# A change to a kernel

A Trainium2 kernel in raw Bass. Each change is traced through the code before it is run; then its result is given, and at the end why.

## The inputs

From the reference program:

~~~python
D_MODEL = 1024
BATCH = 1
SEQ = 1024
DEPTH = 2
GRID_W = 64
CTX_LEN = 256
CHUNK = 128
A_HEADS = 4
A_HEAD_DIM = 128
A_W = A_HEADS * A_HEAD_DIM
B_GROUPS = 4
B_GROUP_DIM = 128
B_W = B_GROUPS * B_GROUP_DIM
AB_IN = 3 * A_W + 2 * B_W
AB_OUT = A_W + B_W
C_HEADS = 16
C_KV_HEADS = 4
C_GROUP = C_HEADS // C_KV_HEADS
C_HEAD_DIM = 64
C_Q_W = C_HEADS * C_HEAD_DIM
C_KV_W = C_KV_HEADS * C_HEAD_DIM
C_IN = 2 * C_Q_W + 2 * C_KV_W
WINDOW = 128
Q_BLOCK = 128
ROPE_BASE = 10000.0
NORM_EPS = 1e-6
NEG_INF = -1e30
N_EVEN = (DEPTH + 1) // 2
N_ODD = DEPTH // 2
DEPTH_2 = 1
D_MIX = D_MODEL
ATTN_WIDTH = D_MIX // 2
HEAD_DIM = 64
N_HEADS = ATTN_WIDTH // HEAD_DIM
CONV_WIDTH = D_MIX - ATTN_WIDTH
CONV_GROUPS = CONV_WIDTH // HEAD_DIM
CONV_K = 31
D_IN = 3 * ATTN_WIDTH + N_HEADS + 2 * CONV_WIDTH
D_FF = int(math.ceil((8 * D_MODEL / 3) / 256) * 256)
N_MOD = 6
EPS = 1e-6
_drawn_inputs = setup_inputs
def setup_inputs(seed=0):
    out = dict(first_inputs(seed))
    for name, value in second_inputs(seed + 1).items():
        if name != "x":
            out[name + "_2"] = value
    return out
def setup_inputs(seed=0):
    import zlib
    import numpy as np
    out = dict(_drawn_inputs(seed))
    spreads = {}
    factors = {'ctx': 4.029,
     'norm_g': 7.674,
     'ada_b': 2.875,
     'v_norm_g': 8.0,
     'spatial_b': 8.0,
     'sink_logit': 8.0,
     'final_g': 2.745,
     'conv_b_2': 40.727,
     'conv_ln_g_2': 16.024,
     'conv_ln_b_2': 64.0,
     'mix_pre_g_2': 3.199,
     'mix_post_g_2': 10.475,
     'ffn_pre_g_2': 3.107,
     'ffn_post_g_2': 12.303,
     'ada_b_2': 3.614}
    for name, (base, spread) in spreads.items():
        noise = np.random.default_rng([zlib.crc32(name.encode()), seed]).standard_normal(out[name].shape)
        drawn = base * np.exp(spread * noise) if base else spread * noise
        out[name] = __import__('jax').numpy.asarray(drawn.astype(out[name].dtype))
    for name, factor in factors.items():
        out[name] = (out[name] * factor).astype(out[name].dtype)
    return out
~~~

## The kernel

This version passes the check below. Parts that the changes do not touch are left out, as marked.

~~~python
import math
from contextlib import ExitStack
import numpy as np
import concourse.bass as bass
from concourse import mybir
F32 = mybir.dt.float32
F32R = mybir.dt.float32r
ALU = mybir.AluOpType
ACT = mybir.ActivationFunctionType
AX = mybir.AxisListType
P = 128
D = 1024
KT = D // P
T = 1024
C = 256
HALF = 512
# ... lines 17 to 21 left out
TAPS = 31
# ... lines 23 to 32 left out
WSLOTS, RSLOTS = 8, 4
# ... lines 34 to 75 left out
def plan():
    tl, slots = [], []
    def slot(kind, src, job):
        slots.append((kind, src, job))
        return len(slots) - 1
    def lin(name, layer, group, part, ws, kts=KT, kind="lin", mid=None, last=False, h="H", **kw):
        tl.append(dict(kind=kind, name=name, layer=layer, group=group, part=part, ws=ws, kts=kts,
                       mid=mid, last=last, h=h, **kw))
    def weights(layer, group, kts=KT):
        return [slot("split", (layer, group, k), None) for k in range(kts)]
    def ev(kind, name, **kw):
        tl.append(dict(kind=kind, name=name, **kw))
    def ada_beside(*vs):
        return [(v, k, x, slot("raw", ("ada", v, k, x), None)) for v in vs for k in range(KT) for x in range(2)]
    def adav(v, n):
        ws = [slot("raw", ("ada", v, k, n), None) for k in range(KT)]
# ... lines 92 to 173 left out
    for g, p in ((0, "h0"), (1, "h0"), (0, "h1"), (0, "c"), (1, "h1"), (1, "c")):
# ... lines 175 to 180 left out
        lin(("abo", g, p), "abo", g, p, w[g], last=p != "h1", midk=7 if p == "c" else 5,
            mid={(0, "h0"): ("adac", 4, 1), (0, "h1"): ("stat", 1, "h0"), (1, "c"): ("stat", 1, "h1")}.get((g, p)))
# ... lines 183 to 194 left out
        tiles = [(v, k, x, slot("raw", ("ada", v, k, x), None)) for k in range(4 * half, 4 * half + 4) for x in range(2)]
        ev("adapool", ("adapool", v, half), ada=tiles, after=("H", "apply", 1, "c", KT - 1))
    ada_pool(6, 0)
    for p in x3:
        lin(("kv", p), "c", "kv", p, w, last=p == "c", kind="kv",
            mid=("stat", 1, "c") if p == "h0" else None)
# ... lines 201 to 206 left out
    for g in range(2):
# ... lines 208 to 212 left out
        for p in x2:
            mid = {(1, "h0"): ("adac", 5, 0), (1, "h1"): ("adac", 5, 1)}.get((g, p))
# ... lines 215 to 219 left out
            if early:
                mid = ("adac", early, None)
# ... lines 222 to 235 left out
    for p in x2:
        for g in (0, 1):
# ... lines 238 to 242 left out
            lin(("co", g, p), "co", g, p, w, last=True, midk=4,
                mid=("adac", late, None) if late else ("stat", 2, "h0"))
            if late:
                ev("adapost", ("adapost", late, None), v=late, n=None)
# ... lines 247 to 249 left out
    for name, p in (("cv", "h0"), ("cg", "h0"), ("cv", "h1"), ("cg", "h1")):
        if (name, p) == ("cv", "h1"):
# ... lines 252 to 267 stand in the diff
    for name in ("q2", "k2", "v2"):
        w = weights("b2", name)
        for p in x2:
            if (name, p) == ("v2", "h1"):
                ev("csum", "csum")
                ev("cmean", ("cmean", "x"))
            else:
                i = SPLITS.index((name, p))
                ev("conv", ("conv", i), i=i)
            lin((name, p), "b2", name, p, w, last=p == "h1", kind="tok" if name == "v2" else "lin", midk=3,
                mid=("cmean", "x") if (name, p) == ("v2", "h1") else None)
# ... lines 279 to 286 left out
    def stats(n, p, mid=False):
# ... lines 288 to 292 left out
    for g, p in ((0, "h0"), (1, "h0"), (0, "h1"), (1, "h1")):
# ... lines 294 to 300 left out
        lin(("wo", g, p), "wo", g, p, w, last=True, midk=(1, 3)[g],
            mid={(0, "h1"): ("stat", 3, "h0"), (1, "h1"): ("stat", 4, "h0")}.get((g, p)))
# ... lines 303 to 308 left out
    def hidden(ch, p, w, last=True, **kw):
        lin(("fi", ch, p), "fi", ch, p, w, last=last, **kw)
    def hidden_out(ch, p, w, last=True, gs=(0, 1)):
# ... lines 312 to 323 left out
    ws = [out_weights(0), out_weights(1)]
# ... lines 325 to 358 left out
def program(nc, a, marks, old):
    TL, SLOTS = plan()
    ctx = ExitStack()
    with ctx:
        slab = ctx.enter_context(nc.sbuf_tensor("slab", [P, 212000 // 4], F32))
        base = [None]
        def at(name, shape, dt, off):
            return nc.alloc_sbuf_tensor_at(name, [P] + shape, dt, offset=BASE + off)
        BASE = 16512
        HREG, WREG, XREG = 0, 81920, 122880
# ... lines 369 to 372 left out
        XRAW = at("XRAW", [10, D], F32, HREG)
        WH, WL = at("WH", [WSLOTS, HALF], F32R, WREG), at("WL", [WSLOTS, HALF], F32R, WREG + 16384)
        RAW = at("RAW", [RSLOTS, HALF], F32, WREG + 32768)
        EARLY = [at("EARLY0", [16, HALF], F32, WREG), at("EARLY1", [16, HALF], F32, HREG + 40960)]
        XX, XC = at("XX", [KT, T], F32, XREG), at("XC", [KT, C], F32, XREG + 32768)
        o = [MREG + 32768]
        def small(name, shape, dt=F32):
            n = 4 * int(np.prod(shape))
            t = at(name, shape, dt, o[0])
            o[0] += -(-n // 32) * 32
            return t
        TM = [small(f"TM{i}", [HALF]) for i in range(3)]
        SUM, RST = small("SUM", [HALF]), small("RST", [HALF])
# ... lines 386 to 388 left out
        ATMP = [at(f"ATMP{x}", [HALF], F32, o_) for x, o_ in enumerate((HREG + 57408, MREG + 20480, XREG + 32768))]
# ... lines 390 to 399 left out
        CS = small("CS", [KT, 4])
# ... lines 401 to 430 left out
        CA = at("CA", [4, T], F32, XREG)
# ... lines 432 to 453 left out
        OUTS = [at(f"OUTS{b}", [2048], F32, HREG + 8192 * b) for b in range(2)]
        Y = at("Y", [KT, T], F32, M)
        LR = [at(f"LR{b}", [KT, HALF], F32, (HREG + 65536, M + 16384)[b]) for b in range(2)]
        PS = ctx.enter_context(nc.psum_tensor("PS", [P, 8, HALF], F32))
# ... lines 458 to 469 left out
        def did(semaphore, *names, by=1):
            counts[semaphore.name] = counts.get(semaphore.name, 0) + by
            for n in names:
                marks[n] = (semaphore, counts[semaphore.name])
        def so_far(semaphore):
            return counts[semaphore.name]
        def upto(*name):
            return of(*name)[1]
        def of(*name):
            name = name[0] if len(name) == 1 else name
            if not old:
                return products_done, 1
            s, v = old[name]
            return semaphores[s.name], v
# ... lines 484 to 487 left out
        products_done, scalar_done = sem("products_done"), sem("scalar_done")
        vector_done, gpsimd_done = sem("vector_done"), sem("gpsimd_done")
        rows_loaded, x_loaded, tables_loaded = sem("rows_loaded"), sem("x_loaded"), sem("tables_loaded")
        late_loaded, spilled, cum_stored = sem("late_loaded"), sem("spilled"), sem("cum_stored")
        raw_loaded = [sem(f"raw_loaded{r}") for r in range(RSLOTS)]
# ... lines 493 to 576 left out
        TB = {w: {x: n for n, x in enumerate(TILES[w])} for w in "cf"}
# ... lines 578 to 583 left out
        def step_at(u, at, steps):
            z = (u - at) // 4
            return z if (u - at) % 4 == 0 and 0 <= z < steps else None
        def key_blocks(z):
            return list(range(1 if z % 8 in (0, 7) else 0, 5))
        splits = [n for n, x in enumerate(SLOTS) if x[0] == "split"]
        WPOS = {n: i % WSLOTS for i, n in enumerate(splits)}
        WPREV = {n: splits[i - WSLOTS] for i, n in enumerate(splits) if i >= WSLOTS}
# ... lines 592 to 598 stand in the diff
            if e["kind"] in ("attc", "attf") or (e["kind"] == "conv" and e["i"] == -3):
                order.append((e["name"], e))
            if e["kind"] == "csum":
                order.append(("conv_over", e))
        setof, prev, lastin = {}, {}, {0: None, 1: None}
        cur, only = 0, None
        for name, e in order:
            if e["kind"] == "conv":
                setof["conv"], only = cur, 1 - cur
                prev["conv"] = [lastin[cur]]
# ... lines 609 to 635 left out
        def bank(name, b, n=HALF, p0=0, p1=P):
            return PS[p0:p1, 4 * setof[name] + b, 0:n]
        def hs(part, k, lo):
            off, n = PARTS[part]
            if part == "c":
                return (HCL if lo else HCH)[:, k, :]
            return (HXL if lo else HXH)[:, k, off:off + n]
# ... lines 643 to 675 left out
        def _(sp):
# ... lines 677 to 822 left out
            for n, (kind, src, _) in enumerate(SLOTS):
                beside(n)
# ... lines 825 to 831 stand in the diff
                if l == "ada":
                    v, n2 = g, src[3]
                    m, c0 = (a["ada_w"][v // 3], (v % 3) * D) if v < 6 else (a["ada_w_2"][0], (v - 6) * D)
                    s = [m[rows, c0 + n2 * HALF:c0 + (n2 + 1) * HALF]]
                elif l == "ab":
                    c0 = ("u", "v", "ga", "xb", "gb").index(g) * HALF
                    s = [a["w_in_ab"][0][rows, c0:c0 + HALF]]
# ... lines 839 to 842 left out
                elif l == "wo":
                    s = [a["w_o_2"][0][rows, g * HALF:(g + 1) * HALF]]
                elif l == "c":
                    c0 = 1024 if g == "kv" else (0 if g[0] == "q" else 1536) + g[1] * HALF
                    s = [a["w_in_c"][0][rows, c0:c0 + HALF]]
# ... lines 848 to 853 stand in the diff
                elif l == "fo":
                    ch, gg = g
# ... lines 856 to 859 left out
                for i, x in enumerate(s):
                    sp.dma_start(dst[:, i * wd:(i + 1) * wd], x).then_inc(raw_loaded[r], 16)
                    did(raw_loaded[r], ("raw", n), by=16)
        @block.gpsimd
        def _(pool):
# ... lines 865 to 871 stand in the diff
                else:
                    pool.wait_ge(products_done, upto("job", ("ada", 0)))
                sw = WPOS[n]
                g.tensor_scalar(WH[:, sw, 0:m], RAW[:, r, 0:m], 1.0, 0.0, ALU.mult, ALU.add).then_inc(gpsimd_done, 1)
                did(gpsimd_done, ("whi", n))
                pool.wait_ge(gpsimd_done, so_far(gpsimd_done))
                g.tensor_tensor(WL[:, sw, 0:m], RAW[:, r, 0:m], WH[:, sw, 0:m].bitcast(F32), ALU.subtract).then_inc(gpsimd_done, 1)
                did(gpsimd_done, ("w", n), ("rawfree", n))
            done = [0]
            def split_until(n):
                while done[0] < min(n, len(SLOTS)):
# ... lines 883 to 893 left out
            def ada_tile(v, k, x, n):
                acc, cond = ada_acc(v, None, x)[:, :], CS[:, k, 2:3] if v >= 6 else CS[:, k, 0:1]
                pool.wait_ge(raw_loaded[n % RSLOTS], upto("raw", n))
                if k == 0:
                    g.tensor_scalar(acc, RAW[:, n % RSLOTS, :], cond, 0.0, ALU.mult, ALU.add).then_inc(gpsimd_done, 1)
# ... lines 899 to 906 left out
            for e in TL:
                if e["kind"] == "conv":
                    ahead = sorted({x["ws"][-1] for x in TL[TL.index(e):] if x.get("ws")})
                    split_until(ahead[0] + 1)
                    for x, t_ in CONV_TAPS[slice(*CONV_SHARES.get(e["i"], (0, 0)))]:
# ... lines 912 to 918 left out
                        dst = CA[:, 3, x * HALF:(x + 1) * HALF] if t_ == TAPS - 1 else ACC3[:, x, :]
# ... lines 920 to 973 left out
        def _(pe):
            mm = nc.tensor.matmul
            def three(out, wh, wl, xh, xl, first, last, group=True):
                kw = {} if group else {"skip_group_check": True}
                mm(out, wh, xh, start=first, stop=False, **kw)
                mm(out, wh, xl, start=False, stop=False, **kw)
                return mm(out, wl, xh, start=False, stop=last, **kw)
            def stat(name, n, part):
# ... lines 982 to 984 left out
                for job_before in prev[name]:
                    pe.wait_ge(*of("free", job_before))
# ... lines 987 to 994 left out
            def conv_sums(name):
                for job_before in prev[name]:
                    pe.wait_ge(*of("free", job_before))
# ... lines 998 to 1002 left out
            def ada_sums(name, v, n):
                for job_before in prev[name]:
                    pe.wait_ge(*of("free", job_before))
                for x in range(2):
                    pe.wait_ge(*of("ada_acc", v, n, KT - 1, x))
                    for j in range(4):
                        c0 = 2 * (4 * n + j) + x if n is not None else 2 * (4 * x + j)
                        ins = mm(bank(name, 0)[:, c0:c0 + 1], ada_acc(v, n, x)[:, j * P:(j + 1) * P], ONF[:, 0:1],
# ... lines 1011 to 1020 stand in the diff
                if kind not in ("attc", "attf", "stat") and not by_bank:
                    for job_before in prev[name]:
                        pe.wait_ge(*of("free", job_before))
                if kind == "params":
                    pe.wait_ge(rows_loaded, upto("rows"))
                    for b in range(3):
                        nr = (P, 64, 124)[b]
                        ins = nc.tensor.transpose(PS[:, 0, b * P:b * P + nr], PROW[0:nr, b, :], IDF[0:nr, 0:nr])
# ... lines 1029 to 1038 left out
                elif kind == "ada":
                    pe.wait_ge(scalar_done, upto("cs"))
                    cond = 0 if e["v"] < 6 else 2
                    for i in range(16):
                        k, b = i // 2, i % 2
                        if i % 4 == 0:
                            pe.wait_ge(*of("early", e["v"], i // 4))
# ... lines 1046 to 1067 left out
                elif kind in ("lin", "tok", "kv"):
# ... lines 1069 to 1071 left out
                    for k in range(kts):
                        sw = WPOS[e["ws"][k]]
                        pe.wait_ge(gpsimd_done, upto("w", e["ws"][k]))
                        if e["h"] == "H":
                            pe.wait_ge(vector_done, upto("H", mk[0], mk[1], part, k))
                            xh, xl = hs(part, k, 0), hs(part, k, 1)
# ... lines 1078 to 1081 left out
                        if kind == "lin":
                            for j in range(4):
                                if f and by_bank:
# ... lines 1085 to 1096 stand in the diff
                                ins = three(bank(name, j, n), WH[:, sw, ws], WL[:, sw, ws], xh, xl, f, l)
                            for tb in range(n // P):
                                ts = slice(tb * P, (tb + 1) * P)
                                o_ = bank(name, 2 + tb // 2)[:, (tb % 2) * 256:(tb % 2) * 256 + 256]
                                ins = three(o_, xh[:, ts], xl[:, ts], WH[:, sw, 256:512], WL[:, sw, 256:512],
                                            f and tb % 2 == 0, l, group=False)
                        nm = []
# ... lines 1104 to 1113 stand in the diff
                            elif e["mid"][0] == "cmean":
                                conv_sums(e["mid"])
                            else:
                                stat(e["mid"], e["mid"][1], e["mid"][2])
                elif kind == "chan":
                    part, half = e["part"], e["half"]
                    pe.wait_ge(vector_done, upto("xbs", "c") if part == "c" else upto("signal", half // 2))
# ... lines 1121 to 1130 left out
                elif kind == "spat":
                    part = e["part"]
                    pe.wait_ge(vector_done, upto("small_split"))
                    for tb in range(PARTS[part][1] // P):
                        pe.wait_ge(vector_done, upto("vn", part, tb))
                        for h in range(4):
                            c_ = slice(h * P, (h + 1) * P)
# ... lines 1138 to 1141 left out
                elif kind == "dft":
                    for x, r in enumerate((e["odd"], e["odd"] + 2)):
                        for q in range(2):
                            for i in range(2):
# ... lines 1146 to 1149 left out
                                for cs in range(2):
                                    w_ = slice(cs * 256, cs * 256 + 256)
                                    for b in range(2):
                                        c0 = (2 * b + q) * 256 + cs * P
                                        dst = bank(name, 2 * x + b)[:, q * 256:q * 256 + 256]
                                        ins = three(dst, HXH[:, hk, c0:c0 + P], HXL[:, hk, c0:c0 + P],
                                                    WH[:, WPOS[n], w_], WL[:, WPOS[n], w_], i + cs == 0, i + cs == 2)
                                if q == 1:
                                    ins.then_inc(products_done, 1)
                                    did(products_done, ("used", n), ("job", name), ("dftr", r))
                elif kind == "dftc":
                    pe.wait_ge(vector_done, upto("AB", 9))
                    hc = [x[:, :, :].rearrange("p k c -> p (k c)") for x in (HCH, HCL)]
                    for kt in range(2):
                        n = e["ws"][kt]
                        pe.wait_ge(gpsimd_done, upto("w", n))
                        for cs in range(2):
                            w_ = slice(cs * 256, cs * 256 + 256)
                            for g in range(4):
# ... lines 1169 to 1184 stand in the diff
                    conv_sums(name)
                elif kind == "out":
                    off = PARTS[e["part"]][0] + e["half"] * 256
# ... lines 1188 to 1194 left out
                elif kind == "attc":
                    for job_before in prev[name]:
                        pe.wait_ge(*of("free", job_before))
                    pe.wait_ge(vector_done, upto("nsk"))
                    tiles = spread("c")
                    for u in range(max(tiles) + PV_LAG["c"] + 1):
# ... lines 1201 to 1225 left out
                        for z, ti in tiles.get(u - PV_LAG["c"], []):
# ... lines 1227 to 1229 left out
                            last = ti == tile_count(z, "c") - 1
# ... lines 1231 to 1247 left out
                elif kind == "attf":
# ... lines 1249 to 1252 left out
                    for u in range(max(tiles) + PV_LAG["f"] + 1):
# ... lines 1254 to 1274 left out
                        for z, j in tiles.get(u - PV_LAG["f"], []):
                            tb, hd, G = TB["f"][z, j], z // 2, z % 2
                            c0 = max(0, j - 4 * G) * P
                            last = j == 4 * G + 3
# ... lines 1279 to 1299 left out
        def _(act):
# ... lines 1301 to 1323 left out
            def weights_high2(z, j):
                tb, c0 = TB["f"][z, j], max(0, j - 4 * (z % 2)) * P
# ... lines 1326 to 1370 left out
            for e in TL:
# ... lines 1372 to 1431 left out
                elif kind in ("stat", "statpost"):
                    n = e["n"]
                    w = PARTS[part][1]
                    nm = ("stat", n, part)
# ... lines 1436 to 1473 left out
                elif kind == "reload":
                    n = e["n"]
                    if n == 0:
                        act.wait_ge(vector_done, upto("H", "ysplit", 0, "c", 7))
                        act.wait_ge(scalar_done, so_far(scalar_done))
                        act.dma_start(XC[:, :, :], XCD).then_inc(x_loaded, 16)
                        did(x_loaded, ("reload", n), by=16)
# ... lines 1481 to 1485 left out
                        act.wait_ge(spilled, upto("ust"))
                    act.dma_start(XX[:, :, :], XR).then_inc(x_loaded, 16)
# ... lines 1488 to 1494 stand in the diff
                        A(XX[:, 4:8, 0:HALF], PS[:, 4 * setof[name]:4 * setof[name] + 4, :], ACT.Copy).then_inc(scalar_done, 1)
                        did(scalar_done, "xb0", ("free", name))
                    elif layer == "ab" and group == "xb" and part == "h1":
                        pass
                    elif layer == "ab" and group == "xb":
# ... lines 1500 to 1503 left out
                    elif layer == "ab" and group in ("u", "gb"):
                        act.wait_ge(spilled, upto("spill", 0))
                        act.wait_ge(vector_done, upto("H", "apply", 0, "c" if part == "c" else "h1", 7))
# ... lines 1507 to 1510 left out
                        dst = XC[:, k0:k0 + 4, :] if part == "c" else XX[:, k0:k0 + 4, off:off + w]
                        A(dst, src, f).then_inc(scalar_done, 1)
                        did(scalar_done, (group, part), ("free", name))
                    elif layer == "ab" and group == "ga":
                        for j in range(4):
                            for use_before in tm_before(name, j):
                                act.wait_ge(*of("tm", use_before))
# ... lines 1518 to 1529 left out
                    elif layer == "c" and group == "kv":
                        per = 1 if part == "c" else 2
                        for j in range(2):
                            for use_before in tm_before(name, per * j):
                                act.wait_ge(*of("tm", use_before))
# ... lines 1535 to 1542 left out
                        for j in range(2):
# ... lines 1544 to 1548 left out
                            c0 = T if part == "c" else off
                            A(KS[0:64, 2 * j, c0:c0 + w], src[0:64, :], ACT.Copy).then_inc(scalar_done, 1)
                            did(scalar_done, ("khi", part, j, 0))
                            A(KS[64:P, 2 * j + 1, c0:c0 + w], src[64:P, :], ACT.Copy).then_inc(scalar_done, 1)
                            did(scalar_done, ("khi", part, j, 1))
                    elif layer == "c":
                        if group[0] == "q":
# ... lines 1556 to 1561 stand in the diff
                                    high_q(name, j - 1)
                                if j > 1:
                                    store_q(name, j - 2, 1)
                            high_q(name, 3)
                            store_q(name, 2, 1)
                            store_q(name, 3, 1)
                        else:
# ... lines 1569 to 1574 stand in the diff
                                act.dma_start(GD[:, group[1] * 4 + j, off:off + w],
                                              tm(name, j)).then_inc(stage_free[TMAT[(name, j)] % 3], 16)
                                did(stage_free[TMAT[(name, j)] % 3], ("tm", (name, j)), by=16)
                    elif layer == "b2":
                        if group == "cv":
# ... lines 1580 to 1591 stand in the diff
                            at_ = SPLITS.index(name)
# ... lines 1593 to 1598 stand in the diff
                            for j in range(4):
                                act.wait_ge(scalar_done, upto("shi", name, j))
                                act.dma_start(split_home(group, off, j, 0), SPH[j][:, :].bitcast(F32) if group != "v2" else
                                              SPH[j][:, :].bitcast(F32).rearrange("p (h n) -> p h n", n=64)).then_inc(split_stored[j], 16)
                                did(split_stored[j], ("sps", name, j), by=16)
                            if group == "v2":
                                store_low(name)
                    elif layer == "wo":
# ... lines 1607 to 1612 stand in the diff
                        ch = group
# ... lines 1614 to 1619 stand in the diff
                            act.wait_ge(vector_done, upto("av", ch, part, j))
                            at_ = FI.index((ch, part))
# ... lines 1622 to 1625 left out
                    elif layer == "fo" and e["ch"] == 0:
                        src = PS[:, 4 * setof[name]:4 * setof[name] + 4, 0:w]
# ... lines 1628 to 1780 left out
                elif kind == "out":
# ... lines 1782 to 1786 left out
                    dst = OUTS[b][:, :]
# ... lines 1788 to 1868 left out
        def _(dve):
# ... lines 1870 to 1914 left out
            for e in TL:
# ... lines 1916 to 2045 left out
                elif kind in ("lin", "tok", "kv"):
                    layer, group = e["layer"], e["group"]
# ... lines 2048 to 2110 left out
                    elif layer == "c" and group == "kv":
                        dve.wait_ge(products_done, upto("job", name))
                        per = 1 if part == "c" else 2
                        c0 = T if part == "c" else off
# ... lines 2115 to 2122 left out
                        for j in range(2):
# ... lines 2124 to 2132 left out
                            v.tensor_tensor(KS[0:64, 2 * j + 1, c0:c0 + w], src[64:P, :],
                                                KS[64:P, 2 * j + 1, c0:c0 + w].bitcast(F32), ALU.subtract).then_inc(vector_done, 1)
# ... lines 2135 to 2141 left out
                    elif layer == "b2" and group == "cg":
                        for j in range(4):
# ... lines 2144 to 2146 left out
                            v.tensor_tensor(x, x, tm(name, j, w), ALU.mult).then_inc(vector_done, 1)
                            did(vector_done, ("ug2", part), ("tm", (name, j)))
                    elif layer == "b2" and group in ("q2", "k2", "v2"):
                        at_ = SPLITS.index(name)
                        for j in range(4):
# ... lines 2152 to 2155 left out
                            if group == "q2":
                                v.scalar_tensor_tensor(SPL[j][:, :], bank(name, j), -SCALE, hi, ALU.mult,
                                                       ALU.subtract).then_inc(vector_done, 1)
                            else:
                                v.tensor_tensor(SPL[j][:, :], bank(name, j), hi, ALU.subtract).then_inc(vector_done, 1)
                            did(vector_done, ("slo", name, j), ("free", name), ("freeb", name, j))
                    elif layer == "fi":
# ... lines 2163 to 2168 stand in the diff
                            dve.wait_ge(scalar_done, upto("ahi", ch, part, j))
                            v.tensor_tensor(AHL[:, j, aslice(ch, part)], tm(name, j), AHH[:, j, aslice(ch, part)].bitcast(F32),
                                                ALU.subtract).then_inc(vector_done, 1)
                            did(vector_done, ("A", ch, part, j), ("tm", (name, j)))
                    elif layer == "fo" and e["ch"] > 0:
# ... lines 2174 to 2178 left out
                        v.tensor_tensor(y, PS[:, 4 * setof[name]:4 * setof[name] + 4, 0:w], y, ALU.add).then_inc(vector_done, 1)
                        did(vector_done, ("yadd", e["ch"], group, part),
                            ("free", name), *[("X", 5, part, group * 4 + j) for j in range(4)])
                elif kind == "spat":
# ... lines 2183 to 2185 left out
                    for h in range(4):
                        for use_before in tm_before(name, h):
                            dve.wait_ge(*of("tm", use_before))
# ... lines 2189 to 2191 left out
                        v.scalar_tensor_tensor(t_, src, col("v_norm_g", h), sb, ALU.mult, ALU.add).then_inc(vector_done, 1)
# ... lines 2193 to 2195 left out
                        v.tensor_tensor(x, x, tm(name, h, w), ALU.mult).then_inc(vector_done, 1)
# ... lines 2197 to 2261 left out
                elif kind == "resid":
# ... lines 2263 to 2266 left out
                    def scaled(k):
                        for use_before in tm_before(name, k):
                            dve.wait_ge(*of("tm", use_before))
                        v.tensor_tensor(tm(name, k, w), ys(part, k), rstd_of(n, part, w), ALU.mult).then_inc(vector_done, 1)
                        did(vector_done, ("rt", n, part, k))
                    scaled(0)
                    for k in range(KT):
# ... lines 2274 to 2277 left out
                        v.scalar_tensor_tensor(x, tm(name, k, w), CO[:, 6 if n == 3 else 7, k:k + 1], x, ALU.mult, ALU.add).then_inc(vector_done, 1)
                        did(vector_done, ("X", 4, part, k) if n == 3 else ("xfin", part, k), ("tm", (name, k)),
                            *([("free", ("stat", n, part))] if name in HOME else []))
                elif kind == "conv":
                    i = e["i"]
                    if i == -3:
                        dve.wait_ge(vector_done, upto("ug2", "h0"))
                        dve.wait_ge(vector_done, upto("upad"))
                        for job_before in prev["conv"]:
                            dve.wait_ge(*of("free", job_before))
                    if i == 0:
                        dve.wait_ge(vector_done, upto("ug2", "h1"))
                    for j, t_, x in CONV_STEPS[slice(*CONV_PARTS[i])]:
                        wc = PC[:, 256 + 4 * t_ + j:257 + 4 * t_ + j]
                        src, acc = U[:, j, x * HALF + t_:(x + 1) * HALF + t_], bank("conv", CONV_BANK[j, x])
# ... lines 2293 to 2298 stand in the diff
                            dve.wait_ge(vector_done, upto("conv", j, t_ - 1, x))
                            if t_ == TAPS - 1:
                                dve.wait_ge(spilled, upto("spill", 2))
                            dst = acc if t_ < TAPS - 1 else CA[:, j, x * HALF:(x + 1) * HALF]
                            v.scalar_tensor_tensor(dst, src, wc, acc, ALU.mult, ALU.add).then_inc(vector_done, 1)
                        did(vector_done, ("conv", j, t_, x), ("free", "conv"))
                elif kind == "csum":
                    for j in range(1, 4):
                        dve.wait_ge(vector_done, so_far(vector_done))
                        if j == 3:
                            dve.wait_ge(gpsimd_done, upto("conv", 3, TAPS - 1, 1))
                        v.tensor_tensor(CSUM[:, :], CA[:, j, :], CA[:, 0, :] if j == 1 else CSUM[:, :],
                                        ALU.add).then_inc(vector_done, 1)
                        did(vector_done, "cmean_sum")
                elif kind == "flog":
                    dve.wait_ge(products_done, upto("job", name))
# ... lines 2315 to 2321 stand in the diff
                    v.tensor_scalar(FC, FA, 0.0, None, ALU.min).then_inc(vector_done, 1)
                    did(vector_done, "fmin")
                    dve.wait_ge(scalar_done, upto("fln"))
                    v.tensor_tensor(FC, FC, FB, ALU.subtract).then_inc(vector_done, 1)
# ... lines 2326 to 2329 left out
                    v.tensor_tensor_scan(FB, FA, FC, 0.0, ALU.mult, ALU.add).then_inc(vector_done, 1)
                    did(vector_done, "cum")
                elif kind == "cmean":
                    dve.wait_ge(scalar_done, upto("cmu"))
                    for j in range(4):
                        v.tensor_tensor(CA[:, j, :], CA[:, j, :], CRST[:, :], ALU.subtract).then_inc(vector_done, 1)
                        did(vector_done, ("cc", j))
                    for j in range(1, 4):
# ... lines 2338 to 2340 left out
                        v.tensor_tensor(CSUM[:, :], CSQ[j % 2][:, :], CSQ[0][:, :] if j == 1 else CSUM[:, :],
                                        ALU.add).then_inc(vector_done, 1)
# ... lines 2343 to 2391 left out
                elif kind == "attf":
# ... lines 2393 to 2396 left out
                    def low2(z, j):
                        tb, c0 = TB["f"][z, j], max(0, j - 4 * (z % 2)) * P
# ... lines 2399 to 2460 left out
~~~

## The check

Each version is built for the chip and then run in the instruction-level simulator with its race detector on. The run must end, and the outputs must be finite and agree with the reference within bounds. A version can fail by a data race, a semaphore race, a deadlock, NaN or inf, wrong values, a read of memory that it has not written, or a refusal by the build. The simulator fills memory that was never written with NaN and refuses most reads of bytes that still belong to an earlier tile. The race detector takes semaphore waits and drains, with what follows from them, as order. Queue order serves between TensorE's matmuls and transposes, except in the row-tile case below; on another engine it does not order a compute instruction's write after an earlier compute instruction's read, whatever the distance. It also counts as data races, when nothing orders them, two engines on one PSUM bank and 32-partition quadrant, reads included; two matmuls from different row tiles of one tiling mode into one bank and quadrant; and two Pool instructions in which different Q7 cores both read or both write the same 16 partitions, the cores being counted from each operand's start partition. A wait on an engine's compute instruction covers its earlier compute instructions. Most reads of SBUF or PSUM bytes last written under another tensor's name are refused, padding included.

## Change 1, to the kernel above

~~~diff
--- before.py
+++ after.py
@@ -252,16 +252,18 @@
             for x in x2:
                 ev("xw", ("xw", x), part=x)
             ev("conv", ("conv", -3), i=-3)
+            w_f = slot("split", ("b2", "f", 0), None)
         if (name, p) == ("cg", "h1"):
             ev("spill", ("spill", 2), n=2)
-            ev("flog", "flog", ws=weights("b2", "f"))
+            ev("flog", "flog", ws=[w_f])
         w = weights("b2", name)
         if (name, p) == ("cg", "h1"):
             ev("conv", ("conv", -2), i=-2)
             ev("conv", ("conv", -1), i=-1)
         if (name, p) == ("cv", "h0"):
             ev("statpost", ("statpost", 2, "h1"), n=2, part="h1")
-        lin((name, p), "b2", name, p, w, last=True, midk=6, mid=("stat", 2, "h1") if (name, p) == ("cv", "h0") else None)
+        lin((name, p), "b2", name, p, w, last=True, midk=6,
+            mid=("stat", 2, "h1") if (name, p) == ("cv", "h0") else None, gates=w_f if (name, p) == ("cv", "h1") else None)
         if (name, p) == ("cv", "h0"):
             normed2("h1", 0, range(KT))
     ev("mask2", "mask2")
@@ -592,7 +594,7 @@
         order = []
         for e in TL:
             if e["kind"] in ("params", "tx", "ada", "adac", "stat", "lin", "tok", "kv", "chan", "spat", "dft",
-                             "dftc", "flog", "out", "small", "adasum", "cvarsum"):
+                             "dftc", "out", "small", "adasum", "cvarsum"):
                 order.append((e["name"], e))
                 if e.get("mid"):
                     order.append((e["mid"], e))
@@ -825,7 +827,7 @@
                 r = n % RSLOTS
                 if n >= RSLOTS:
                     sp.wait_ge(*of("rawfree", n - RSLOTS))
-                w = 8 if src[:2] == ("b2", "f") else HALF
+                w = 8 * KT if src[:2] == ("b2", "f") else HALF
                 dst = RAW[:, r, 0:w]
                 l, g, k = src[0], src[1], src[2]
                 rows = slice(k * P, (k + 1) * P)
@@ -848,6 +850,13 @@
                 elif l == "b2":
                     c0 = {"q2": 0, "k2": 512, "v2": 1024, "f": 1536, "cv": 1544, "cg": 2056}[g]
                     s = [a["w_in_2"][0][rows, c0:c0 + w]]
+                    if g == "f":
+                        with nc.allow_non_contiguous_dma(reason="eight columns"):
+                            sp.dma_start(dst.rearrange("p (k f) -> p k f", f=8),
+                                         a["w_in_2"][0].rearrange("(k p) n -> p k n", p=P)[:, :, c0:c0 + 8]
+                                         ).then_inc(raw_loaded[r], 16)
+                        did(raw_loaded[r], ("raw", n), by=16)
+                        continue
                 elif l == "fi":
                     m = a["w_ffn_in_2"][0]
                     s = [m[rows, g * 256:(g + 1) * 256], m[rows, HID + g * 256:HID + (g + 1) * 256]]
@@ -865,7 +874,7 @@
             g = nc.gpsimd
             def split(n):
                 r, w = n % RSLOTS, n % WSLOTS
-                m = 8 if SLOTS[n][1][:2] == ("b2", "f") else HALF
+                m = 8 * KT if SLOTS[n][1][:2] == ("b2", "f") else HALF
                 pool.wait_ge(raw_loaded[n % RSLOTS], upto("raw", n))
                 if n in WPREV:
                     pool.wait_ge(products_done, upto("used", WPREV[n]))
@@ -1011,10 +1020,23 @@
                                  start=True, stop=True)
                 ins.then_inc(products_done, 1)
                 did(products_done, ("job", name))
+            def gate_logits(k, n):
+                if k == 0:
+                    pe.wait_ge(gpsimd_done, upto("w", n))
+                    for job_before in prev["conv"]:
+                        pe.wait_ge(*of("free", job_before))
+                c_ = slice(8 * k, 8 * k + 8)
+                for b, p in enumerate(("h0", "h1")):
+                    pe.wait_ge(vector_done, upto("H", "apply", 2, p, k))
+                    ins = three(bank("conv", 2 + b, p1=8), WH[:, WPOS[n], c_], WL[:, WPOS[n], c_],
+                                hs(p, k, 0), hs(p, k, 1), k == 0, k == KT - 1)
+                if k == KT - 1:
+                    ins.then_inc(products_done, 1)
+                    did(products_done, ("used", n), ("job", "flog"))
             for e in TL:
                 kind, name = e["kind"], e["name"]
                 if kind in ("sum", "apply", "coef", "spill", "abload", "ysplit", "reload", "statpost", "conv",
-                            "hload", "xw", "resid", "adav", "adapost", "attc_pre", "signal", "abfetch", "csum", "cmean", "cvar", "adapool", "mask2"):
+                            "hload", "xw", "resid", "adav", "adapost", "attc_pre", "signal", "abfetch", "csum", "cmean", "cvar", "adapool", "mask2", "flog"):
                     continue
                 part = e.get("part")
                 by_bank = kind in ("lin", "tok") and prev[name] and BANKWISE(prev[name][0])
@@ -1085,12 +1107,18 @@
                                     pe.wait_ge(*of("freeb", prev[name][0], j))
                                 ws = slice(j * P, (j + 1) * P)
                                 ins = three(bank(name, j, n), WH[:, sw, ws], WL[:, sw, ws], xh, xl, f, l)
+                                if l and j < 3:
+                                    ins.then_inc(products_done, 1)
+                                    did(products_done, ("jobb", name, j))
                         elif kind == "tok":
                             for tb in range(n // P):
                                 if f and by_bank:
                                     pe.wait_ge(*of("freeb", prev[name][0], tb))
                                 ts = slice(tb * P, (tb + 1) * P)
                                 ins = three(bank(name, tb), xh[:, ts], xl[:, ts], WH[:, sw, :], WL[:, sw, :], f, l)
+                                if l and tb < n // P - 1:
+                                    ins.then_inc(products_done, 1)
+                                    did(products_done, ("jobb", name, tb))
                         else:
                             for j in range(2):
                                 ws = slice(j * P, (j + 1) * P)
@@ -1104,10 +1132,12 @@
                         if e["last"]:
                             nm.append(("used", e["ws"][k]))
                         if l:
-                            nm.append(("job", name))
+                            nm += [("job", name), ("jobb", name, 3)]
                         if nm:
                             ins.then_inc(products_done, 1)
                             did(products_done, *nm)
+                        if e.get("gates") is not None:
+                            gate_logits(k, e["gates"])
                         if e["mid"] and k == e.get("midk", 5):
                             if e["mid"][0] == "adac":
                                 ada_sums(e["mid"], e["mid"][1], e["mid"][2])
@@ -1169,16 +1199,6 @@
                                 c0 = kt * D + g * 256 + cs * P
                                 ins = three(bank(name, g, C), hc[0][:, c0:c0 + P], hc[1][:, c0:c0 + P],
                                             WH[:, WPOS[n], w_], WL[:, WPOS[n], w_], kt + cs == 0, kt + cs == 2)
-                        ins.then_inc(products_done, 1)
-                        did(products_done, ("used", n), ("job", name))
-                elif kind == "flog":
-                    for k in range(KT):
-                        n = e["ws"][k]
-                        pe.wait_ge(gpsimd_done, upto("w", n))
-                        for b, p in enumerate(("h0", "h1")):
-                            pe.wait_ge(vector_done, upto("H", "apply", 2, p, k))
-                            ins = three(bank(name, b, p1=8), WH[:, WPOS[n], 0:8], WL[:, WPOS[n], 0:8],
-                                        hs(p, k, 0), hs(p, k, 1), k == 0, k == KT - 1)
                         ins.then_inc(products_done, 1)
                         did(products_done, ("used", n), ("job", name))
                 elif kind == "cvarsum":
@@ -1488,7 +1508,9 @@
                     did(x_loaded, ("reload", n), by=16)
                 elif kind in ("lin", "tok", "kv"):
                     layer, group = e["layer"], e["group"]
-                    act.wait_ge(products_done, upto("job", name))
+                    by_bank = layer in ("b2", "wo", "fi") or (layer == "c" and group[0] in "qg")
+                    if not by_bank:
+                        act.wait_ge(products_done, upto("job", name))
                     off, w = PARTS[part]
                     if layer == "ab" and group == "xb" and part == "h0":
                         act.wait_ge(spilled, upto("spill", 0))
@@ -1556,6 +1578,7 @@
                             for j in range(4):
                                 for use_before in tm_before(name, 2 * j):
                                     act.wait_ge(*of("tm", use_before))
+                                act.wait_ge(products_done, upto("jobb", name, j))
                                 A(tm(name, 2 * j), bank(name, j), ACT.Copy, scale=-SCALE).then_inc(scalar_done, 1)
                                 did(scalar_done, ("kf", name, j), ("free", name))
                                 if j:
@@ -1569,6 +1592,7 @@
                             for j in range(4):
                                 for use_before in tm_before(name, j):
                                     act.wait_ge(*of("tm", use_before))
+                                act.wait_ge(products_done, upto("jobb", name, j))
                                 A(tm(name, j), bank(name, j), ACT.Silu).then_inc(scalar_done, 1)
                                 did(scalar_done, ("gs", name, j), ("free", name))
                                 act.wait_ge(scalar_done, so_far(scalar_done))
@@ -1580,12 +1604,14 @@
                             if part == "h0":
                                 act.wait_ge(vector_done, upto("upad"))
                             for j in range(4):
+                                act.wait_ge(products_done, upto("jobb", name, j))
                                 A(U[:, j, 30 + off:30 + off + w], bank(name, j, w), ACT.Copy).then_inc(scalar_done, 1)
                                 did(scalar_done, ("uv", part), ("free", name), ("freeb", name, j))
                         elif group == "cg":
                             for j in range(4):
                                 for use_before in tm_before(name, j):
                                     act.wait_ge(*of("tm", use_before))
+                                act.wait_ge(products_done, upto("jobb", name, j))
                                 A(tm(name, j, w), bank(name, j, w), ACT.Sigmoid).then_inc(scalar_done, 1)
                                 did(scalar_done, ("gasilu", name, j), ("free", name), ("freeb", name, j))
                         else:
@@ -1593,6 +1619,7 @@
                             for j in range(4):
                                 if at_:
                                     act.wait_ge(split_stored[j], upto("sps", SPLITS[at_ - 1], j))
+                                act.wait_ge(products_done, upto("jobb", name, j))
                                 A(SPH[j][:, :], bank(name, j), ACT.Copy,
                                   scale=-SCALE if group == "q2" else 1.0).then_inc(scalar_done, 1)
                                 did(scalar_done, ("shi", name, j))
@@ -1607,6 +1634,7 @@
                         if group == 0 and part == "h0":
                             act.wait_ge(vector_done, upto("H", "hload", 2, "h1", 7))
                         for j in range(4):
+                            act.wait_ge(products_done, upto("jobb", name, j))
                             A(Y[:, group * 4 + j, off:off + w], bank(name, j), ACT.Copy).then_inc(scalar_done, 1)
                             did(scalar_done, ("X", 3, part, group * 4 + j), ("free", name), ("freeb", name, j))
                     elif layer == "fi":
@@ -1614,6 +1642,7 @@
                         for j in range(2):
                             for use_before in tm_before(name, j):
                                 act.wait_ge(*of("tm", use_before))
+                            act.wait_ge(products_done, upto("jobb", name, j))
                             A(tm(name, j), bank(name, j), ACT.Silu).then_inc(scalar_done, 1)
                             did(scalar_done, ("gsl", ch, part, j))
                         for j in range(2):
@@ -2163,6 +2192,7 @@
                         ch = group
                         for j in range(2):
                             dve.wait_ge(scalar_done, upto("gsl", ch, part, j))
+                            dve.wait_ge(products_done, upto("jobb", name, 2 + j))
                             v.tensor_tensor(tm(name, j), bank(name, 2 + j), tm(name, j), ALU.mult).then_inc(vector_done, 1)
                             did(vector_done, ("av", ch, part, j), ("free", name))
                         for j in range(2):
@@ -2293,6 +2323,8 @@
                         if t_ == 0:
                             if j == 2:
                                 dve.wait_ge(vector_done, upto("conv", x, TAPS - 1, 0))
+                            elif x:
+                                dve.wait_ge(vector_done, upto("free", "flog"))
                             v.tensor_scalar(acc, src, wc, col("conv_b_2", j), ALU.mult,
                                             ALU.add).then_inc(vector_done, 1)
                         else:
@@ -2315,7 +2347,7 @@
                     dve.wait_ge(vector_done, so_far(vector_done))
                     FA, FB, FC = (x[0:8, :] for x in FL)
                     dve.wait_ge(rows_loaded, upto("rows"))
-                    src = PS[0:8, 4 * setof[name]:4 * setof[name] + 2, :].rearrange("p b n -> p (b n)")
+                    src = PS[0:8, 4 * setof["conv"] + 2:4 * setof["conv"] + 4, :].rearrange("p b n -> p (b n)")
                     v.tensor_scalar(FA, src, SM[0:8, 48:49], None, ALU.add).then_inc(vector_done, 1)
                     did(vector_done, "fz", ("free", name))
                     dve.wait_ge(vector_done, so_far(vector_done))
~~~

### Trace

1. The diff, hunk by hunk:
- Plan: slot `w_f` (one split slot) is taken before `weights("b2","cv")` of h1. `flog` gets `ws=[w_f]`, and lin `("cv","h1")` gets `gates=w_f`.
- Bank order: `"flog"` leaves the list, so it has no set of its own.
- SP: RAW width is 64 for f, and one strided DMA fills it on `raw_loaded[r]`.
- Pool: `split` of f covers 64 columns of WH/WL.
- PE: `gate_logits` writes conv banks 2 and 3 on 8 partitions. `flog` joins the skipped kinds. `jobb` marks are added, and the old flog branch is removed.
- ACT: the whole-job wait is dropped for b2, wo, fi and c q/g, and `jobb` waits are added in its place.
- DVE: fi waits on `jobb` 2+j. Conv with x = 1 waits on `("free","flog")`. The flog source becomes conv banks 2..3.

2. DMA for f. The destination is RAW[:, r, 0:64] viewed as p, k, f with 8×8. The source is w_in_2 viewed as p, k, n, columns 1536..1543. Shapes agree at [128, 8, 8]. Dim 0 is the partition on the SBUF side. The unused `s` slice is columns 1536:1600, which is in range, and `continue` skips the ordinary DMA after `did` has recorded `("raw", n)` by 16. Pool reads exactly columns 0:64, all of them written. This closes.

3. `jobb` on PE. At the last k, j = 0, 1, 2 increment on their own `ins`, and j = 3 increments through `nm += [("job", name), ("jobb", name, 3)]`. No instruction carries two increments. For tok with n = 512, tb = 0..2 plus 3 gives the same. The Trainium skill (the TensorE page) states that matmuls complete in program order, so `jobb` j covers every accumulation into bank j. ACT reads bank 0 while PE writes bank 1, which are different banks. This closes.

4. ACT branches without the job wait. q, g, cv, cg, q2/k2/v2, wo and fi (banks 0, 1) all have a printed `jobb` wait before the read. For `kv`, `group[0]` is "k", so the whole-job wait stays. On DVE, fi reads bank 2+j after `upto("jobb", name, 2 + j)`. The DVE wait lines for cg and the b2 splits are partly left out, so nothing is concluded there.

5. Banks of the gates. `gate_logits` waits for `prev["conv"]` at k = 0, then writes banks 2 and 3 of the conv set. Does conv -3 write there? `CONV_BANK` is left out. The wait `upto("conv", x, TAPS - 1, 0)` for j = 2 shows that (2, x) reuses the bank of (x, 0). The `elif x` wait puts (0,1) and (1,1) behind the flog read. If x = 0 sits on banks 0 and 1, no bank is shared. The printed lines do not settle the table.

6. DVE flog. It waits for `upto("job", name)`, marked by `did(products_done, ("used", n), ("job", "flog"))` at k = 7. `("free","flog")` is marked with "fz". flog stands in TL in the `("cg","h1")` iteration, after conv -3 and before conv 0 (which waits for ug2 h1). DVE therefore has no self-wait here, provided the x = 1 steps begin with part 0.

7. Weight slots, by hand. `WSLOTS, RSLOTS = 8, 4`. `splits` lists the slots of kind "split" in creation order. In the iteration for `("cv","h1")`, the printed hunk runs `w_f = slot("split", ...)`, then skips the cg condition, then `w = weights("b2", name)`, which makes KT = 8 more. Let `w_f` be split number i. Then cv weight k is split number i + 1 + k:
- k = 0: i+1, WPOS (i+1) % 8
- k = 3: i+4
- k = 6: i+7, the last free position
- k = 7: i+8, WPOS (i+8) % 8 = i % 8, the same position as `w_f`.

Nothing is created between them. `xw` and conv are events, and raw slots would not enter `splits` anyway.

8. What does Pool wait for before split i+8? `WPREV = {n: splits[i - WSLOTS] ...}` gives WPREV of cv weight 7 as `w_f`. In `split`, `pool.wait_ge(products_done, upto("used", WPREV[n]))` waits for `("used", w_f)`.

9. Who marks `("used", w_f)`? Only `gate_logits`, under `if k == KT - 1`, on its last matmul. That call stands inside the lin loop over k, after the lin matmuls and the `if nm:` increment of the same k. With k = 7 the order on PE is:
- `pe.wait_ge(gpsimd_done, upto("w", e["ws"][7]))`, i.e. split i+8 finished
- lin matmuls for k = 7, job increment
- gate matmuls for k = 7, increment marked `("used", w_f)`.

So PE waits for Pool's split i+8, and Pool's split i+8 waits for a PE increment that comes later in PE's own queue.

10. Can the threshold be met by other increments? `upto` returns the running count of `products_done` at the mark. That semaphore is raised on PE, and every increment before this one in program order is needed to reach that number. The gate increment at k = 7 is the last of them, so nothing else reaches it. Could Pool do split i+8 elsewhere? WH/WL are written by the one Pool stream in slot order, and split i+8 has this wait. Could `w` be shared with an earlier part? `weights` is called anew for each (name, p), and this lin has `last=True` with its own eight.

11. Did the old order avoid this? There f had eight slots after cv's weights and the flog branch marked `("used", n)` at each k, so each was freed before cg's weight k needed its place. The new lifetime of `w_f` spans all eight cv weights, i.e. nine live positions for eight slots. At k = 0..6 the gates run without trouble. At k = 7 both engines stop, on every schedule.

12. Does anything fail sooner? The earlier part of the program has only the extra increments and per-bank waits of c q/g, checked in steps 3 and 4. Operands stay legal: 8-column stationary slices at offset 8k, output partitions 0..7. The set choice after the removal makes `("cg","h1")` follow `("cv","h1")`, whose ACT branch marks both `free` and `freeb`. No earlier fault is found.

13. Weighing. The unsettled conv bank table is only a possible fault. The cycle in steps 7 to 10 is certain: Pool, at cv weight 7, waits for the gate product that PE issues after consuming cv weight 7. The forecast is a deadlock in the `("cv","h1")` product at k = 7.

Verdict before the run: it deadlocks (chance of passing: 3 in 100).

### Result

The version deadlocked.

~~~text
DeadlockException: Deadlock detected!
simulate(): machine quiescent with 11 timeline(s) still parked — deadlock:
  Core 0: PE waits for PL, PL waits for PE.
  Core 0: PE is stuck at I-13218 (EventSemaphore, just before kernel.py:987): gpsimd_done (Sem103) is 749 and must be >= 751. PL I-3663 (TensorScalarPtr, kernel.py:884) would add 1, but PL is stuck at it; 604 more instructions would add to it.
  Core 0: PL is stuck at I-3663 (TensorScalarPtr, kernel.py:884): products_done (Sem100) is 817 and must be >= 822. PE I-13221 (Matmult, kernel.py:989) would add 1, but comes 3 instructions after I-13218, where PE is stuck; 763 more instructions would add to it.
  Core 0: ACT is stuck at I-21908 (Activation, kernel.py:1608): products_done (Sem100) is 817 and must be >= 818. PE I-13221 (Matmult, kernel.py:989) would add 1, but comes 3 instructions after I-13218, where PE is stuck; 763 more instructions would add to it.
  Core 0: SP is stuck at I-1136 (DMACopy, kernel.py:870): gpsi
~~~

## Trying a fix

Steps 7 to 10 found this fault. PL at 817 needs `products_done` 822: 818 to 821 are the four `jobb` increments of k = 7, 822 is the gate's, all behind PE's wait for `gpsimd_done` 751. The gates of k must precede that wait; the message is cut at SP.

~~~diff
--- before.py
+++ after.py
@@ -1093,4 +1093,6 @@
                     mk = HMAKER.get(e["layer"])
                     for k in range(kts):
+                        if e.get("gates") is not None:
+                            gate_logits(k, e["gates"])
                         sw = WPOS[e["ws"][k]]
                         pe.wait_ge(gpsimd_done, upto("w", e["ws"][k]))
@@ -1137,6 +1139,4 @@
                             ins.then_inc(products_done, 1)
                             did(products_done, *nm)
-                        if e.get("gates") is not None:
-                            gate_logits(k, e["gates"])
                         if e["mid"] and k == e.get("midk", 5):
                             if e["mid"][0] == "adac":
~~~

The last gate product now needs only `w_f`, the normed rows and the matmuls before k = 7, so its increment frees the position before PE waits for cv weight 7. The marks are recounted in the new order, and no slot or space is added. The remaining risk is the unprinted `CONV_BANK` table, or a race in the per-bank waits that the deadlock hid; both look small. Chance of passing: 79 in 100.

The patched version passed the check.

The run confirms that the patch cures the cycle; the patched version was not run on a chip. "The gates of k must precede that wait" is too broad: moving just the last gate's call would do. At k = 0 `gate_logits` waits for the frees of `prev["conv"]`.

## Why change 1 failed

A ring slot's next split may wait only for a release that PE can reach without that split's own result. The rule comes from the code: `WPREV` looks back `WSLOTS` splits, and PE runs its queue in order. Before the change, eight separate f slots, each marked `used` by a flog branch between cv and cg, protected these lines. A chip would hang too (not run): the Trainium skill's page on debugging hangs lists unsatisfiable semaphore waits as a cause.

The trace in hindsight. Steps 7 to 10 decided it, and they hold. Step 11's "nine live positions for eight slots" is false as a count of slots live at once: this lin has `last=True`, so PE marks each cv slot `used` at its own k. What matters is that `w_f` is still held when the ring, filled in fixed order, comes back to its position at the eighth draw after it. Step 12 names only c q/g as earlier changes, but `("cv", "h0")` and `("cg", "h0")` also run earlier with per-bank waits; step 4 had covered their ACT branches and left the DVE waits of cg open. Neither slip touches the forecast.

Step 5 left the conv bank table open, and step 12's "The set choice after the removal" rested on left-out lines. Step 6 also carried a proviso about where the x = 1 steps begin. The failing run stops before it can settle these. The patched version keeps conv banks 2 and 3 for the gates and passes, so the simulator finds no fault there; that settles nothing about a chip.

To carry over. When a change makes a ring slot live across other draws from the ring, count the draws between taking the slot and releasing it; once they reach the number of slots, the release must not come after a product that needs the slot's next occupant.
